# A change to a kernel

A Trainium2 kernel in raw Bass. Each change is traced through the code before it is run; then its result is given, and at the end why.

## The inputs

From the reference program:

~~~python
D_MODEL = 2048
BATCH = 1
SEQ = 256
DEPTH = 1
D_CONV = 512
N_CONV_GROUPS = 4
D_ATT = 1024
N_HEADS = 8
HEAD_DIM = 128
D_CFM = 512
N_CFM_GROUPS = 4
D_MIX = D_CONV + D_ATT + D_CFM
D_IN = 3 * D_CONV + 3 * D_ATT + 2 * D_CFM
SHORT_CONV_W = 3
CFM_CONV_W = 31
MOBA_BLOCK = 256
MOBA_TOPK = 3
Q_CHUNK = 64
N_GROUPS = 4
EXPERTS_PER_GROUP = 8
N_EXPERTS = N_GROUPS * EXPERTS_PER_GROUP
TOPK_IN_GROUP = 2
D_EXPERT = 512
ROW_BLOCK = 128
EPS = 1e-6
NEG = -1e30
kernel_name = 'hymba_parallel_conv_moba_conformer_hmoe'
_drawn_inputs = setup_inputs
def setup_inputs(seed: int = 0) -> dict:
    key = jax.random.key(seed)
    ks = jax.random.split(key, 20)
    L, D = DEPTH, D_MODEL
    def nrm(k, shape, scale):
        return jax.random.normal(k, shape, jnp.float32) * scale
    return {
        'x': nrm(ks[0], (BATCH, SEQ, D), 1.0),
        'norm1_g': 1.0 + nrm(ks[1], (L, D), 0.01),
        'w_in': nrm(ks[2], (L, D, D_IN), D ** -0.5),
        'conv_a_w': nrm(ks[3], (L, SHORT_CONV_W, D_CONV), SHORT_CONV_W ** -0.5),
        'conv_c_w': nrm(ks[4], (L, CFM_CONV_W, D_CFM), CFM_CONV_W ** -0.5),
        'conv_c_b': nrm(ks[5], (L, D_CFM), 0.01),
        'ln_c_g': 1.0 + nrm(ks[6], (L, D_CFM), 0.01),
        'ln_c_b': nrm(ks[7], (L, D_CFM), 0.01),
        'w_out': nrm(ks[8], (L, D_MIX, D), D_MIX ** -0.5),
        'norm2_g': 1.0 + nrm(ks[9], (L, D), 0.01),
        'router_g_w': nrm(ks[10], (L, D, N_GROUPS), D ** -0.5),
        'router_g_b': nrm(ks[11], (L, N_GROUPS), 0.01),
        'router_e_w': nrm(ks[12], (L, D, N_EXPERTS), D ** -0.5),
        'router_e_b': nrm(ks[13], (L, N_EXPERTS), 0.01),
        'w_gate': nrm(ks[14], (L, N_EXPERTS, D, D_EXPERT), D ** -0.5),
        'w_up': nrm(ks[15], (L, N_EXPERTS, D, D_EXPERT), D ** -0.5),
        'w_down': nrm(ks[16], (L, N_EXPERTS, D_EXPERT, D), D_EXPERT ** -0.5),
        'final_g': 1.0 + nrm(ks[17], (D,), 0.01),
    }
def setup_inputs(seed=0):
    import zlib
    import numpy as np
    out = dict(_drawn_inputs(seed))
    spreads = {}
    factors = {'norm1_g': 2.909,
     'conv_c_b': 3.441,
     'ln_c_g': 14.004,
     'ln_c_b': 49.054,
     'norm2_g': 3.218,
     'router_g_b': 8.883,
     'router_e_b': 19.693,
     'final_g': 180.779}
    for name, (base, spread) in spreads.items():
        noise = np.random.default_rng([zlib.crc32(name.encode()), seed]).standard_normal(out[name].shape)
        drawn = base * np.exp(spread * noise) if base else spread * noise
        out[name] = __import__('jax').numpy.asarray(drawn.astype(out[name].dtype))
    for name, factor in factors.items():
        out[name] = (out[name] * factor).astype(out[name].dtype)
    return out
~~~

## The kernel

This version passes the check below. Parts that the changes do not touch are left out, as marked.

~~~python
from contextlib import ExitStack
import concourse.bass as bass
from concourse import mybir
ALU = mybir.AluOpType
ACT = mybir.ActivationFunctionType
AX = mybir.AxisListType
F32 = mybir.dt.float32
F32R = mybir.dt.float32r
BF16 = mybir.dt.bfloat16
I32 = mybir.dt.int32
U32 = mybir.dt.uint32
P = 128
S = 256
T = S // P
D = 2048
C = D // P
NB = 512
J = NB // P
# ... lines 19 to 22 left out
E = GROUPS * PER_GROUP
SLOTS = 2 * S
W_ROWS = 64
OVER = SLOTS // W_ROWS - 1
HD = D // 2
EPS = 1e-6
STAGES = 4
CM = C // STAGES
PARTS = 3
CW = C * NB // STAGES
MASKED = -3.0e33
COL_BG, COL_CG, COL_XV, COL_Q, COL_K, COL_V, COL_A, COL_GATE = 0, 512, 1024, 1536, 2560, 3584, 4608, 5120
FIRST_BLOCKS = [COL_A, COL_GATE, COL_CG, COL_XV, COL_BG]
N_FIRST = len(FIRST_BLOCKS)
N_HALVES = N_HEADS // HALF_HEADS
OUT_BLOCK0 = N_FIRST + 3 * N_HALVES
MOE_BLOCK0 = OUT_BLOCK0 + D // NB
QUARTERS = 4
BLOCKS = D // NB
PIECES = 6
RING = 9
EARLY = 7
FIRST_LOADS = EARLY
TURN = (7, 8, 0, 1, 2, 3, 4, 5, 6)
HALVED = (7, 8, 9, 10, 11, 12, 15, 16)
CROWD_SLOTS = (0, 1, 2, 6, 7, 8)
FINAL_SLOT = 3
ROUND = 3
# ... lines 51 to 57 stand in the diff
ROUNDS = (E - 1) // ROUND
assert MOE_BLOCK0 % 3 == 0 and PARTS == 3 and C % STAGES == 0
R_WA, R_WC = 0, TAPS_A
R_CB = R_WC + TAPS_C
R_LG, R_LB = R_CB + 1, R_CB + 2
N_PAR = R_LB + 1
def hybrid_moe_program(nc, a, out):
    with ExitStack() as ctx:
        def sb(name, shape, dt=F32):
            return ctx.enter_context(nc.sbuf_tensor(name, shape, dt))
        def sem(name):
            return ctx.enter_context(nc.semaphore(name))
        x_tok = sb("x_tok", [P, T, D])
        with ExitStack() as early:
            bias_d = early.enter_context(nc.sbuf_tensor("bias_d", [P, 3 * P], F32))
            rstdT = early.enter_context(nc.sbuf_tensor("rstdT", [P, S], F32))
            parT = early.enter_context(nc.sbuf_tensor("parT", [P, J, N_PAR], F32))
            rw = early.enter_context(nc.sbuf_tensor("rw", [P, C, RW], F32))
        pick = sb("pick", [P, T, SLOTS], F32R)
        starts = sb("starts", [P, E + OVER + 1])
        counts = sb("counts", [P, E + OVER])
        over = sb("over", [P, 4, E])
        gate_part = sb("gate_part", [P, T, E])
        mine = sb("mine", [P, 2, T, E])
        masked = sb("masked", [P, T, E])
        with ExitStack() as early:
            h_both = early.enter_context(nc.sbuf_tensor("h_both", [P, C * 2 * S], F32R))
            stage = [early.enter_context(nc.sbuf_tensor(f"stage{m}", [P, CW], F32)) for m in range(STAGES)]
            w_hi = [early.enter_context(nc.sbuf_tensor(f"w_hi{i}", [P, CW], F32R)) for i in range(PARTS)]
            w_lo = [early.enter_context(nc.sbuf_tensor(f"w_lo{i}", [P, CW], F32R)) for i in range(PARTS)]
        ring = [sb(f"ring{k}", [P, PIECE]) for k in range(EARLY)]
        ZC = S + TAPS_A - 1
        HCW = S + TAPS_C - 1
        Q0, K0, V0 = 0, HALF_HEADS * S, 2 * HALF_HEADS * S
        CV0 = V0 + T * NB
# ... lines 93 to 100 left out
        def u3(at, a_, b_, pat="p (a b) -> p a b"):
            return zone_u[:, at:at + a_ * b_].rearrange(pat, a=a_)
# ... lines 103 to 121 left out
        sq_out = (pick[:, 0, :], rows_now[:, :])
        win_t = sb("win", [P, C * W_ROWS])
        win = win_t[:, :].rearrange("p (c n) -> p c n", c=C)
        xT = win_t[:, :].rearrange("p (t n) -> p t n", t=T)
        y_rows = sb("y_rows", [P, HD])
        ident = sb("ident", [P, P])
        warm = sb("warm", [1, 1])
        ones = sb("ones", [P, P])
        before = sb("before", [P, P])
        g1 = sb("g1", [P, C])
        g2 = sb("g2", [P, C])
        g2r = sb("g2r", [P, BLOCKS, J])
        rbias = sb("rbias", [P, RW])
        small = sb("small", [P, 72])
        lg = sb("lg", [P, T, RW])
        gmax = sb("gmax", [P, T, GW])
        emax = sb("emax", [P, T, GW])
        gidx = sb("gidx", [P, T, GW], U32)
# ... lines 140 to 147 stand in the diff
        root_of = sb("root_of", [P, T, E + OVER])
        root_row = sb("root_row", [P, 16])[:, 0:1]
        pos = sb("pos", [P, T, E])
        crowd_mask = sb("crowd_mask", [P, E])
        crowd_now = sb("crowd_now", [P, T, E])
        crowd_kept = sb("crowd_kept", [P, T])
        sq_final = sb("sq_final", [P, T, D // NB])
        ramp = sb("ramp", [P, E])
        iota_row = sb("iota_row", [P, SLOTS])
        grp_of = sb("grp_of", [P, E])
        ones_b = sb("ones_b", [P, P], BF16)
        before_b = sb("before_b", [P, P], BF16)
        from_b = sb("from_b", [P, P], BF16)
        iota_win = sb("iota_win", [P, 2 * W_ROWS])
        start_i = sb("start_i", [1, E + OVER + 1], I32)
        over_i = sb("over_i", [1, 2 * OVER], I32)
        with ExitStack() as mixers:
            y_hi, y_lo = (mixers.enter_context(nc.sbuf_tensor(n, [P, C * S], F32R)) for n in ("y_hi", "y_lo"))
        ring += [zone_u[:, k * PIECE:(k + 1) * PIECE] for k in range(RING - EARLY)]
        final_w = ring[FINAL_SLOT][:, 0:D]
# ... lines 168 to 170 left out
        yT_hi, yT_lo = (z[:, :].rearrange("p (c s) -> p c s", c=C) for z in (y_hi, y_lo))
        def x_of(z, t, c):
            return x_split[:, z, t, c // CM, c % CM, :]
        def x_block(z, t, b):
            return x_split[:, z, t, :, :, b * NB // C:(b + 1) * NB // C]
        def x_rows(t, b):
            return x_tok[:, t, b * NB:(b + 1) * NB].rearrange("p (k q c) -> p q c k", q=QUARTERS, c=CM)
        bank = [ctx.enter_context(nc.psum_tensor(f"bank{i}", [P, NB], F32)) for i in range(8)]
# ... lines 179 to 181 left out
        w_loaded = [sem(f"w_loaded{m}") for m in range(STAGES)]
        hi_made = sem("hi_made")
        lo_made = sem("lo_made")
        used = sem("used")
        consts = sem("consts")
        pads = sem("pads")
        rw_ready = sem("rw_ready")
# ... lines 189 to 194 stand in the diff
        gates_exp = sem("gates_exp")
        index_ready = sem("index_ready")
        places_done = sem("places_done")
        sums_done = sem("sums_done")
        places_saved = sem("places_saved")
# ... lines 200 to 207 left out
        sq_made = sem("sq_made")
        warm_set = sem("warm_set")
        mean_sq = sem("mean_sq")
        root = sem("root")
        h_ready = sem("h_ready")
# ... lines 213 to 246 left out
        mixed_added = sem("mixed_added")
# ... lines 248 to 274 left out
        fin_root = sem("fin_root")
        fin_ready = sem("fin_ready")
        stored = sem("stored")
        def col(i, n=1):
            return small[:, i:i + n]
# ... lines 280 to 286 stand in the diff
        UPPER = slice(W_ROWS, 2 * W_ROWS)
        FINAL_PARTS = tuple((t, slice(lo, hi)) for t, lo, hi in ((0, 0, D // 2), (0, D // 2, D), (1, 0, D // 2),
                                                                 (1, D // 2, D)))
        FIRST_CONSTS, MASK_CONSTS, ROUTE_CONSTS = 2, 4, 9
        ROUTER_LOADS, RW_STEPS = 16 * 6, 2
        w_in = a["w_in"][0].rearrange("(p c) n -> p c n", c=C)
        w_out = a["w_out"][0].rearrange("(c p) n -> p c n", p=P)
        def chunk(n):
            return n + 1
        def columns(w, c0):
            return [w[:, m * CM:(m + 1) * CM, bass.ds(c0, NB)] for m in range(STAGES)]
        def expert_pieces(e):
            gate, up, down = (a[n][0][bass.ds(e, 1)].rearrange("e (p x) n -> p (e x n)", p=P)
                              for n in ("w_gate", "w_up", "w_down"))
            half = [slice(h * PIECE, (h + 1) * PIECE) for h in range(2)]
            return [w[:, at] for at in half for w in (gate, up)] + [down[:, at] for at in half]
        HALF = (slice(0, PART), slice(PART, PIECE))
        def piece_at(e, k):
# ... lines 305 to 307 left out
            turn, at = divmod(n - FIRST_LOADS, RING)
# ... lines 309 to 312 left out
        def load(sp, b, chunks):
            for m, src in enumerate(chunks):
                if not (isinstance(b, int) and b == 0):
                    sp.wait_ge(lo_made, chunk(4 * b + (m - 4)))
                dst = stage[m][:, :]
                if len(src.shape) == 3:
                    dst = dst.rearrange("p (c n) -> p c n", c=CM)
                sp.dma_start(dst, src).then_inc(w_loaded[m], 16)
        def split_hi(act, b, br, m):
            act.wait_ge(w_loaded[m], b * 16 + 16)
            if not (isinstance(b, int) and 4 * b + m < PARTS):
                act.wait_ge(used, chunk(4 * b + (m - PARTS)))
            nc.scalar.activation(w_hi[(br + m) % PARTS][:, :], stage[m][:, :], ACT.Copy).then_inc(hi_made, 1)
        def split_lo(dve, b, br, m):
            i = (br + m) % PARTS
            dve.wait_ge(hi_made, chunk(4 * b + m))
# ... lines 329 to 332 left out
        SCORE_BANK, TURN_BANK, OUT_BANK = (6, 7, 0, 1), (2, 3, 6, 7), (4, 5, 0, 1)
        SORT_BANK, GROUP = (1, 3, 6, 2, 7, 5), 4
        MEAN_BANK, VAR_BANK, MIXED_BANK = 6, 2, (2, 0)
# ... lines 336 to 338 left out
        def _(sp):
            for t in range(T):
                sp.dma_start(x_tok[:, t, :], a["x"][0, t * P:(t + 1) * P, :]).then_inc(x_loaded[t], 16)
# ... lines 342 to 345 left out
            for n, c0 in enumerate(FIRST_BLOCKS):
                load(sp, n, columns(w_in, c0))
                if n == 0:
                    sp.dma_start(g2[:, :], a["norm2_g"][0].rearrange("(p c) -> p c", c=C)).then_inc(router_loaded, 16)
                    sp.dma_start(g2r[:, :, :], a["norm2_g"][0].rearrange("(b p j) -> p b j", b=BLOCKS, j=J)).then_inc(router_loaded, 16)
                    sp.dma_start(rg.rearrange("p (b g) -> p b g", b=BLOCKS),
                                 a["router_g_w"][0].rearrange("(b p j) g -> p b (j g)", b=BLOCKS, j=J)).then_inc(router_loaded, 16)
                    sp.dma_start(re.rearrange("p (b g) -> p b g", b=BLOCKS),
                                 a["router_e_w"][0].rearrange("(b p j) g -> p b (j g)", b=BLOCKS, j=J)).then_inc(router_loaded, 16)
                    sp.dma_start(rbias[:, 0:GROUPS], a["router_g_b"].broadcast_to([P, GROUPS])).then_inc(router_loaded, 16)
                    sp.dma_start(rbias[:, GW:], a["router_e_b"].broadcast_to([P, E])).then_inc(router_loaded, 16)
# ... lines 357 to 363 left out
            for b in range(BLOCKS):
                load(sp, OUT_BLOCK0 + b, columns(w_out, b * NB))
                if b == 1:
                    sp.wait_ge(used, chunk(4 * OUT_BLOCK0 - 1))
# ... lines 368 to 371 left out
            sp.wait_ge(lo_made, chunk(LAST_OUT + 1))
            load_piece(slot_of(0, gate_last), first[gate_last])
            sp.wait_ge(lo_made, chunk(LAST_OUT + 3))
            load_piece(slot_of(0, up_last), first[up_last])
            sp.wait_ge(used, chunk(LAST_OUT + 2))
            load_piece(slot_of(0, down_first), first[down_first])
            sp.wait_ge(used, chunk(LAST_OUT + 3))
# ... lines 379 to 392 left out
            for k in (up_first, gate_last):
                for h in range(2):
                    sp.wait_ge(sorted_done, CM * (2 * (k == gate_last) + h + 1))
# ... lines 396 to 437 left out
            for j in range(J):
                k, at = down_first + j // 2, HALF[j % 2]
# ... lines 440 to 506 left out
        def _(act):
# ... lines 508 to 515 left out
            for t in range(T):
                act.wait_ge(x_loaded[t], 16)
                nc.scalar.activation(h_tok[:, t, :], x_tok[:, t, :], ACT.Square, accum_out=SS[:, t:t + 1]).then_inc(sum_sq, 1)
            act.wait_ge(mean_sq, 1)
            nc.scalar.activation(RT_, MS, ACT.Sqrt).then_inc(root, 1)
# ... lines 521 to 537 left out
            def a_out():
                act.wait_ge(pads, 2)
                act.wait_ge(used, chunk(3))
                for j in range(J):
                    nc.scalar.activation(hcT[:, j, TAPS_C - 1:HCW], bank[j][:, S:], ACT.Copy).then_inc(proj_act, 1)
            def gate_out():
                act.wait_ge(used, chunk(7))
                for j in range(J):
                    nc.scalar.activation(tmpT[:, j, :], bank[4 + j][:, S:], ACT.Copy).then_inc(proj_act, 1)
# ... lines 547 to 549 left out
            def cg_out():
                act.wait_ge(used, chunk(11))
                for j in range(J):
                    nc.scalar.activation(zT[:, j, TAPS_A - 1:ZC], bank[j][:, S:], ACT.Copy).then_inc(proj_act, 1)
            def xv_out():
                act.wait_ge(used, chunk(15))
                for j in range(J):
                    nc.scalar.activation(xvT[:, j, :], bank[4 + j][:, S:], ACT.Copy).then_inc(proj_act, 1)
# ... lines 558 to 561 left out
            act.wait_ge(used, chunk(19))
            for j in range(J):
                nc.scalar.activation(bgT[:, j, :], bank[j][:, S:], ACT.Copy).then_inc(proj_act, 1)
            for j in range(J):
                act.wait_ge(y_f32, j + 1)
                nc.scalar.activation(yT_hi[:, j, :], tmpT[:, j, :], ACT.Copy).then_inc(y_hi_made, 1)
            for f in range(N_HALVES):
# ... lines 569 to 573 left out
                act.wait_ge(used, chunk(4 * b0 + 3))
                for j in range(J):
                    nc.scalar.activation(qT[:, j, :], bank[4 + j][:, S:], ACT.Copy, scale=float(P) ** -0.5).then_inc(proj_act, 1)
# ... lines 577 to 580 left out
                act.wait_ge(used, chunk(4 * b0 + 7))
                for j in range(J):
                    nc.scalar.activation(kT[:, j, :], bank[j][:, S:], ACT.Copy).then_inc(proj_act, 1)
# ... lines 584 to 589 left out
                for h in range(HALF_HEADS):
                    act.wait_ge(neg_max, g + (h + 1))
                    for lo, hi, i in ((0, P, 2 * h), (P, 3 * P, 2 * h + 1)):
                        nc.scalar.activation(logits[:, h, lo:hi], logits[:, h, lo:hi], ACT.Exp, bias=NMAX[:, i:i + 1],
                                             accum_out=ESUM[:, i:i + 1]).then_inc(exps, 1)
                split_hi(act, b0 + 3, nb, 0)
                if f == N_HALVES - 1:
                    act.wait_ge(ln_eps, 1)
                    nc.scalar.activation(rstdT[:, :], rstdT[:, :], ACT.Sqrt).then_inc(ln_root, 1)
                split_hi(act, b0 + 3, nb, 1)
                act.wait_ge(used, chunk(4 * b0 + 11))
                for t in range(T):
                    nc.scalar.activation(v_tok[:, t, :], bank[4 + t][:, :], ACT.Copy).then_inc(proj_act, 1)
                for h in range(HALF_HEADS):
                    act.wait_ge(probs_turned, g + (h + 1))
                    nc.scalar.activation(logits[:, h, :], bank[TURN_BANK[h]][:, 0:SOFT], ACT.Copy).then_inc(probsT_ready, 1)
                for h in range(HALF_HEADS):
                    act.wait_ge(att_out, g + (h + 1))
                    nc.scalar.activation(yT_hi[:, bass.ds(g + (J + h), 1), :].rearrange("p a s -> p (a s)"),
                                         bank[OUT_BANK[h]][:, 0:S], ACT.Copy).then_inc(y_hi_made, 1)
# ... lines 610 to 614 left out
            for j in range(J):
                act.wait_ge(ln_out, j + 1)
                nc.scalar.activation(yT_hi[:, 3 * J + j, :], cvT[:, j, :], ACT.Copy).then_inc(y_hi_made, 1)
            split_hi(act, OUT_BLOCK0, OUT_BLOCK0 % 3, 3)
            nc.scalar.activation(warm[:, :], warm[:, :], ACT.Sqrt)
            def squares(b, t):
                act.wait_ge(mixed_added, T * b + t + 1)
                if b > 0:
                    act.wait_ge(sq_made, T * (b - 1) + t + 1)
                nc.scalar.activation(sq_out[t], x_tok[:, t, b * NB:(b + 1) * NB],
                                     ACT.Square, accum_out=sq_parts[:, t, b:b + 1]).then_inc(sq_made, 1)
            def rows_hi(b, t):
                act.wait_ge(mixed_added, T * b + t + 1)
                nc.scalar.activation(x_block(0, t, b), x_rows(t, b), ACT.Copy).then_inc(x_hi_made, 1)
            def turned_out(b):
                act.wait_ge(x_turned, T * b + 1)
                nc.scalar.activation(xT[:, 0, :], bank[4][:, :], ACT.Copy).then_inc(xT_act, 1)
            for b in range(1, BLOCKS):
                split_block(OUT_BLOCK0 + b, (OUT_BLOCK0 + b) % 3, nothing)
                turned_out(b - 1)
                for t in range(T):
# ... lines 636 to 646 stand in the diff
                nc.scalar.activation(gexp[:, t, :], lg[:, t, 0:GW], ACT.Exp, bias=NEG_GM[:, t:t + 1],
                                     accum_out=GSUM[:, t:t + 1]).then_inc(gates_exp, 1)
            nc.scalar.activation(Q2, DIFF, ACT.Exp).then_inc(gates_exp, 1)
            act.wait_ge(router_loaded, ROUTER_LOADS)
            nc.scalar.activation(warm[:, :], warm[:, :], ACT.Silu)
            def window(t):
                first = act.value_load(start_i[0:1, bass.ds(t, 1)], min_val=0, max_val=SLOTS)
                nc.scalar.activation(win, x_sorted_from(first), ACT.Copy).then_inc(win_ready, 1)
            def silu_rows(t):
                act.wait_ge(root_made, t + 1)
                act.wait_ge(in_used, QUARTERS * t + QUARTERS)
                nc.scalar.activation(silu_g[:, :], bank[0][0:W_ROWS, :], ACT.Silu,
                                     scale=root_row[0:W_ROWS, :]).then_inc(silu_done, 1)
            def turned_rows(t):
# ... lines 661 to 663 left out
                nc.scalar.activation(gatesT[:, :], bank[4][:, 0:T * P], ACT.Copy).then_inc(gatesT_ready, 1)
                act.wait_ge(down_used, J * t + J)
                nc.scalar.activation(y_rows[:, 0:NB], bank[4][:, :], ACT.Copy).then_inc(y_act, 1)
# ... lines 667 to 689 left out
            with act.If(flag > 0):
# ... lines 691 to 693 left out
                act.wait_ge(returned, RETURNS * (E + OVER) + RETURNS // 2)
            def final_squares(t, i):
                n = BACK_ORDER[i]
                act.wait_ge(returned, RETURNS * (E - 1) + RETURNS // 2 + t * (D // NB) + i + 1)
                nc.scalar.activation(zone_u[:, (4 * t + n) * NB:(4 * t + n + 1) * NB], x_tok[:, t, n * NB:(n + 1) * NB],
                                     ACT.Square, accum_out=sq_final[:, t, n:n + 1]).then_inc(fin_squared, 1)
            def final_root(t):
                act.wait_ge(fin_ms, t + 1)
                nc.scalar.activation(RT_[:, t:t + 1], MS[:, t:t + 1], ACT.Sqrt).then_inc(fin_root, 1)
# ... lines 703 to 710 left out
        def _(dve):
# ... lines 712 to 717 left out
            def rstd_of(n):
                dve.wait_ge(sum_sq, 2 * n)
                V.tensor_scalar(MS, SS, 1.0 / D, EPS, ALU.mult, ALU.add).then_inc(mean_sq, 1)
                dve.wait_ge(root, n)
# ... lines 722 to 724 left out
            for t in range(T):
                V.tensor_scalar(h_tok[:, t, :], x_tok[:, t, :], RSTD[:, t:t + 1], None, ALU.mult).then_inc(h_ready, 1)
# ... lines 727 to 742 left out
            def summed(n, j, at, former, scale=1.0):
                dve.wait_ge(proj_act, former + j + 1)
                V.scalar_tensor_tensor(at, bank[4 * (n % 2) + j][:, 0:S], scale, at, ALU.mult, ALU.add).then_inc(proj_sum, 1)
# ... lines 746 to 764 left out
            def taps(first, last):
                with dve.Fori(first, last) as i:
                    for j in range(J):
                        dve.wait_ge(conv_tap, i * J + (j + 1 - J))
                        V.scalar_tensor_tensor(cvT[:, j, :], hcT[:, j, bass.ds(i, S)], parT[:, j, bass.ds(i + R_WC, 1)],
                                               cvT[:, j, :], ALU.mult, ALU.add).then_inc(conv_tap, 1)
# ... lines 771 to 808 left out
            for j in range(J):
                dve.wait_ge(y_hi_made, j + 1)
                V.tensor_tensor(yT_lo[:, j, :], tmpT[:, j, :], yT_hi[:, j, :].bitcast(F32), ALU.subtract).then_inc(ya_ready, 1)
# ... lines 812 to 815 left out
            for f in range(N_HALVES):
# ... lines 817 to 849 left out
                if f == N_HALVES - 1:
                    dve.wait_ge(ln_mean, 1)
                    for j in range(J):
                        V.scalar_tensor_tensor(cvT[:, j, :], bank[MEAN_BANK][:, 0:S], -1.0 / NB, cvT[:, j, :], ALU.mult,
                                               ALU.add).then_inc(ln_centred, 1)
# ... lines 855 to 857 left out
                if f == N_HALVES - 1:
                    dve.wait_ge(ln_var, 1)
                    V.tensor_scalar(rstdT[:, :], bank[VAR_BANK][:, 0:S], 1.0 / NB, EPS, ALU.mult, ALU.add).then_inc(ln_eps, 1)
# ... lines 861 to 868 left out
                if f == N_HALVES - 1:
                    dve.wait_ge(ln_root, 1)
                    link(V.reciprocal(rstdT[:, :], rstdT[:, :]))
                    for j in range(J):
                        V.tensor_tensor(cvT[:, j, :], cvT[:, j, :], rstdT[:, :], ALU.mult).then_inc(ln_scaled, 1)
                for h in range(HALF_HEADS):
                    dve.wait_ge(y_hi_made, g + (J + h + 1))
                    at = bass.ds(g + (J + h), 1)
                    V.tensor_tensor(yT_lo[:, at, :].rearrange("p a s -> p (a s)"), bank[OUT_BANK[h]][:, 0:S],
                                    yT_hi[:, at, :].bitcast(F32).rearrange("p a s -> p (a s)"),
                                    ALU.subtract).then_inc(att_copied, 1)
                split_lo(dve, b0 + 3, nb, 2)
            for j in range(J):
                dve.wait_ge(y_hi_made, J + N_HEADS + j + 1)
# ... lines 883 to 893 stand in the diff
            def rows_lo(b, t):
                dve.wait_ge(x_hi_made, T * b + t + 1)
                V.tensor_tensor(x_block(1, t, b), x_rows(t, b), x_block(0, t, b).bitcast(F32),
                                ALU.subtract).then_inc(x_lo_made, 1)
            def former_block(b, m):
                if m == 0 and b >= 2:
                    for t in range(T):
                        rows_lo(b - 2, t)
                if m == 1:
                    add_mixed(b - 1)
            for b in range(1, BLOCKS):
                split_block(OUT_BLOCK0 + b, (OUT_BLOCK0 + b) % 3, lambda m: former_block(b, m))
# ... lines 906 to 912 stand in the diff
                ins.then_inc(route_step, 1)
# ... lines 914 to 976 stand in the diff
                    n[t] = did(V.scalar_tensor_tensor(mine[:, k, t, :], iota_row[:, 0:E], choice(t, k), bank[4 + t][:, 0:E],
                                                      ALU.is_equal, ALU.mult, accum_out=SLOT[:, k * T + t:k * T + t + 1]))
                after(n[t])
                n[t] = did(V.tensor_scalar(pick[:, t, :], iota_row[:, :], SLOT[:, t:t + 1], None, ALU.is_equal))
                after(n[t])
                V.scalar_tensor_tensor(pick[:, t, :], iota_row[:, :], SLOT[:, T + t:T + t + 1],
                                       pick[:, t, :].bitcast(F32), ALU.is_equal, ALU.add).then_inc(pick_ready, 1)
            rows_lo(BLOCKS - 1, 1)
# ... lines 985 to 995 left out
            a1 = did(V.tensor_copy(starts[:, 0:E], s33[:, 0:E]))
# ... lines 997 to 1038 left out
            def made_roots(t):
                dve.wait_ge(gates_turned, t + 1)
                V.tensor_reduce(root_row[:, :], bank[4][:, 0:T * P], AX.X, ALU.add).then_inc(root_made, 1)
            def return_rows(t, h, banks):
                for i, n in enumerate(BACK_ORDER):
                    dve.wait_ge(scattered, RETURNS * t + (4 * h + i + 1))
                    at = x_tok[:, h, n * NB:(n + 1) * NB]
                    V.scalar_tensor_tensor(at, bank[banks[n]][:, :], gate_of[:, h, bass.ds(t, 1)], at, ALU.mult,
                                           ALU.add).then_inc(returned, 1)
# ... lines 1048 to 1058 left out
            def upper_rows(t):
# ... lines 1060 to 1062 left out
                V.tensor_copy(y_rows[:, NB:HD], bank[5][:, :]).then_inc(y_dve, 1)
# ... lines 1064 to 1069 left out
            a1 = did(V.tensor_scalar(SHARE2, Q2, 1.0, None, ALU.add))
            after(a1)
            a1 = did(V.tensor_tensor(SHARE2, SHARE2, GSUM, ALU.mult))
            after(a1)
            a1 = did(V.reciprocal(SHARE1, SHARE2))
            after(a1)
            a1 = did(V.tensor_tensor(SHARE1, SHARE1, RT_, ALU.mult))
            after(a1)
            a1 = did(V.tensor_tensor(SHARE2, SHARE1, Q2, ALU.mult))
# ... lines 1079 to 1110 left out
            with dve.If(flag > 0):
                mask, now, kept = crowd_mask[:, :], crowd_now[:, :, :], crowd_kept[:, :]
                for i in range(OVER):
                    crowd_link(V.tensor_scalar(mask, ramp[:, :], KOV[:, i:i + 1], None, ALU.is_equal))
                    every = mask.unsqueeze(1).broadcast_to([P, T, E])
# ... lines 1116 to 1130 left out
            def final_mean(t):
                dve.wait_ge(fin_squared, (D // NB) * (t + 1))
                link(V.tensor_reduce(SS[:, t:t + 1], sq_final[:, t, :], AX.X, ALU.add))
                V.tensor_scalar(MS[:, t:t + 1], SS[:, t:t + 1], 1.0 / D, EPS, ALU.mult, ALU.add).then_inc(fin_ms, 1)
# ... lines 1135 to 1144 left out
        def _(pe):
            M = nc.tensor
# ... lines 1147 to 1162 left out
            pe.wait_ge(h_ready, T)
            turn_all()
            def parts(b, br, m):
                pe.wait_ge(lo_made, chunk(4 * b + m))
                i = (br + m) % PARTS
                return w_hi[i][:, :], w_lo[i][:, :]
            def products(dst, pairs, start, stop):
                for i, (stationary, moving) in enumerate(pairs):
                    ins = M.matmul(dst, stationary, moving, start=start and i == 0, stop=stop and i == 2)
                return ins
            def channels(b, br, banks, before_chunk=None):
                for m in range(STAGES):
                    if before_chunk is not None:
                        before_chunk(m)
                    hi, lo = parts(b, br, m)
                    for j in range(J):
                        for i in range(CM):
                            c, at = m * CM + i, slice(i * NB + j * P, i * NB + (j + 1) * P)
                            both = h_both[:, c * 2 * S:(c + 1) * 2 * S]
                            if c < C - 1:
                                M.matmul(banks[j][:, :], hi[:, at], both, start=(c == 0), stop=False)
                                ins = M.matmul(banks[j][:, 0:S], lo[:, at], hT_hi[:, c, :], start=False, stop=False)
                            else:
# ... lines 1186 to 1202 stand in the diff
            for b in range(N_FIRST):
                if b in (2, 3, 4):
                    pe.wait_ge(proj_sum, J * (b - 1))
                channels(b, b % 3, bank[4 * (b % 2):4 * (b % 2) + 4], turned_chunks if b == 0 else None)
            pe.wait_ge(proj_sum, 4 * J)
            for f in range(N_HALVES):
# ... lines 1209 to 1223 left out
                def all_scores(m):
# ... lines 1225 to 1231 left out
                    for h in range(HALF_HEADS):
                        dst = bank[SCORE_BANK[h]]
                        M.matmul(dst[:, 0:P], qT[:, h, 0:P], kT[:, h, 0:P], start=True, stop=True)
                        M.matmul(dst[:, P:SOFT], qT[:, h, P:S], kT[:, h, :], start=True, stop=True).then_inc(scores, 1)
# ... lines 1236 to 1243 left out
                for h in range(HALF_HEADS):
                    pe.wait_ge(probs_ready, g + (h + 1))
                    for i in range(3):
                        ins = M.transpose(bank[TURN_BANK[h]][:, i * P:(i + 1) * P], logits[:, h, i * P:(i + 1) * P], ident[:, :])
                    ins.then_inc(probs_turned, 1)
                pe.wait_ge(proj_act, pa + (2 * J + T))
                for h in range(HALF_HEADS):
                    pe.wait_ge(probsT_ready, g + (h + 1))
                    dst, hd = bank[OUT_BANK[h]], slice(h * P, (h + 1) * P)
                    M.matmul(dst[:, 0:P], v_tok[:, 0, hd], logits[:, h, 0:P], start=True, stop=True)
                    M.matmul(dst[:, P:S], v_tok[:, 0, hd], logits[:, h, P:2 * P], start=True, stop=False)
                    M.matmul(dst[:, P:S], v_tok[:, 1, hd], logits[:, h, 2 * P:SOFT], start=False, stop=True).then_inc(att_out, 1)
            def mixers_done(m):
                if m == 0:
                    pe.wait_ge(ya_ready, J)
                if m == 1:
                    pe.wait_ge(att_copied, HALF_HEADS + HALF_HEADS)
                if m == 2:
# ... lines 1262 to 1308 stand in the diff
            def sort_part(c, t, z):
                last = t == T - 1 and z == 1
                ins = M.matmul(bank[SORT_BANK[c % len(SORT_BANK)]][:, :], x_of(z, t, c), pick[:, t, :],
                               start=(t == 0 and z == 0), stop=last)
                if last:
                    ins.then_inc(sorted_done, 1)
            def first_group():
                for t in range(T):
                    pe.wait_ge(pick_ready, t + 1)
                    for z in range(2):
                        pe.wait_ge(x_lo_made if z else x_hi_made, T * (BLOCKS - 1) + t + 1)
# ... lines 1320 to 1330 left out
            def gate_up(t, q, gate, up, rows_of):
                half = (q % 2) * PART
                for i in range(C // QUARTERS):
                    c, at = q * (C // QUARTERS) + i, slice(half + i * NB, half + (i + 1) * NB)
# ... lines 1335 to 1353 left out
            def down(t, first, last, arrived):
# ... lines 1355 to 1358 left out
                for j in range(J):
                    arrived(j)
                    for n in range(2):
                        for upper in range(2):
                            at = (j % 2) * PART + (2 * upper + n) * NB
# ... lines 1364 to 1367 left out
            def scatter(t, h, banks):
# ... lines 1369 to 1371 left out
                for n in BACK_ORDER:
                    rows_at = UPPER if n >= 2 else slice(0, W_ROWS)
                    at = (n % 2) * NB
# ... lines 1375 to 1394 left out
            def first_expert(q):
                pe.wait_ge(sorted_dve, CM // 2 * (q + 1))
                pe.wait_ge(sorted_act, CM // 2 * (q + 1))
# ... lines 1398 to 1492 left out
~~~

## The check

Each version is built for the chip and then run in the instruction-level simulator with its race detector on. The run must end, and the outputs must be finite and agree with the reference within bounds. A version can fail by a data race, a semaphore race, a deadlock, NaN or inf, wrong values, a read of memory that it has not written, or a refusal by the build. The simulator fills memory that was never written with NaN and refuses most reads of bytes that still belong to an earlier tile. The race detector takes semaphore waits and drains, with what follows from them, as order. Queue order serves between TensorE's matmuls and transposes, except in the row-tile case below; on another engine it does not order a compute instruction's write after an earlier compute instruction's read, whatever the distance. It also counts as data races, when nothing orders them, two engines on one PSUM bank and 32-partition quadrant, reads included; two matmuls from different row tiles of one tiling mode into one bank and quadrant; and two Pool instructions in which different Q7 cores both read or both write the same 16 partitions, the cores being counted from each operand's start partition. A wait on an engine's compute instruction covers its earlier compute instructions. Most reads of SBUF or PSUM bytes last written under another tensor's name are refused, padding included.

## Change 1, to the kernel above

~~~diff
--- before.py
+++ after.py
@@ -51,7 +51,7 @@
 PIECE = C * NB // 2
 PART = PIECE // 2
 HC = C // 2
-KEEP_ROUTE, KEEP_PICK = 30, 24
+KEEP_ROUTE, KEEP_PICK = 20, 24
 GW = 8
 RW = GW + E
 RETURNS = 2 * BLOCKS
@@ -140,8 +140,7 @@
         eidx = sb("eidx", [P, T, GW], U32)
         gexp = sb("gexp", [P, T, GW])
         sq_parts = sb("sq_parts", [P, T, BLOCKS])
-        below = sb("below", [P, T, E + 1])
-        index = sb("index", [P, T, E + 1], BF16)
+        index = sb("index", [P, T, 2, E + 1], BF16)
         s33 = sb("s33", [P, E + 1])
         rank = sb("rank", [P, T, E + OVER])
         gate_of = sb("gate_of", [P, T, E + OVER])
@@ -189,6 +188,8 @@
         x_turned = sem("x_turned")
         xT_act = sem("xT_act")
         xT_dve = sem("xT_dve")
+        xT_half = sem("xT_half")
+        mixed_first = sem("mixed_first")
         scored = sem("scored")
         route_step = sem("route_step")
         gates_in = sem("gates_in")
@@ -280,7 +281,6 @@
         SS, MS, RT_, RSTD = col(0, 2), col(2, 2), col(4, 2), col(6, 2)
         NMAX, ESUM, ERCP, MAX = (small[:, 8 * i:8 * i + 8] for i in range(1, 5))
         NEG_GM, DIFF, GSUM, Q2, SHARE1, SHARE2 = (col(20 + 2 * i, 2) for i in range(6))
-        GRP = col(32, 2)
         CHOICE = small[:, 34:38]
         SLOT = small[:, 48:52]
         KOV, NONE = small[:, 52:52 + OVER], small[:, 52 + OVER:52 + 2 * OVER]
@@ -636,11 +636,16 @@
                     squares(b - 1, t)
                 for t in range(T):
                     rows_hi(b - 1, t)
+            def root_of_tile(t):
+                act.wait_ge(mean_sq, 1 + t + 1)
+                nc.scalar.activation(RT_[:, t:t + 1], MS[:, t:t + 1], ACT.Sqrt).then_inc(root, 1)
             rows_hi(BLOCKS - 1, 0)
+            root_of_tile(0)
             turned_out(BLOCKS - 1)
             squares(BLOCKS - 1, 1)
-            act.wait_ge(mean_sq, 2)
-            nc.scalar.activation(RT_, MS, ACT.Sqrt).then_inc(root, 1)
+            act.wait_ge(x_turned, T * (BLOCKS - 1) + 2)
+            nc.scalar.activation(xT[:, 1, 0:NB // 2], bank[5][:, 0:NB // 2], ACT.Copy).then_inc(xT_half, 1)
+            root_of_tile(1)
             rows_hi(BLOCKS - 1, 1)
             act.wait_ge(gates_in, 2)
             for t in range(T):
@@ -883,11 +888,13 @@
                 V.tensor_tensor(yT_lo[:, 3 * J + j, :], cvT[:, j, :], yT_hi[:, 3 * J + j, :].bitcast(F32),
                                 ALU.subtract).then_inc(yc_ready, 1)
             split_lo(dve, OUT_BLOCK0, OUT_BLOCK0 % 3, 3)
+            def add_tile(b, t):
+                at = x_tok[:, t, b * NB:(b + 1) * NB]
+                V.tensor_tensor(at, at, bank[MIXED_BANK[b % 2] + t][:, :], ALU.add).then_inc(mixed_added, 1)
             def add_mixed(b):
                 dve.wait_ge(used, chunk(4 * (OUT_BLOCK0 + b) + 3))
                 for t in range(T):
-                    at = x_tok[:, t, b * NB:(b + 1) * NB]
-                    V.tensor_tensor(at, at, bank[MIXED_BANK[b % 2] + t][:, :], ALU.add).then_inc(mixed_added, 1)
+                    add_tile(b, t)
             def turned_out(b):
                 dve.wait_ge(x_turned, T * b + T)
                 V.tensor_copy(xT[:, 1, :], bank[5][:, :]).then_inc(xT_dve, 1)
@@ -906,7 +913,6 @@
                 turned_out(b - 1)
             for t in range(T):
                 rows_lo(BLOCKS - 2, t)
-            add_mixed(BLOCKS - 1)
             route = [0]
             def did(ins):
                 route[0] += 1
@@ -914,63 +920,88 @@
                 return route[0]
             def after(n):
                 dve.wait_ge(route_step, n)
-            dve.wait_ge(sq_made, T * (BLOCKS - 2) + 1)
-            dve.wait_ge(mixed_added, T * (BLOCKS - 1) + 1)
-            last = x_tok[:, 0, (BLOCKS - 1) * NB:]
-            squared = did(V.scalar_tensor_tensor(sq_out[0], last, 1.0, last, ALU.mult, ALU.mult,
-                                                 accum_out=sq_parts[:, 0, BLOCKS - 1:BLOCKS]))
-            turned_out(BLOCKS - 1)
-            dve.wait_ge(sq_made, T * BLOCKS - 1)
-            after(squared)
-            after(did(V.tensor_reduce(SS, sq_parts[:, :, :], AX.X, ALU.add)))
-            V.tensor_scalar(MS, SS, 1.0 / D, EPS, ALU.mult, ALU.add).then_inc(mean_sq, 1)
-            dve.wait_ge(root, 2)
-            V.reciprocal(RSTD, RT_).then_inc(h_ready, 1)
-            dve.wait_ge(h_ready, T + 1)
+            LAST = BLOCKS - 1
+            def mean_of_tile(t):
+                after(did(V.tensor_reduce(SS[:, t:t + 1], sq_parts[:, t, :], AX.X, ALU.add)))
+                V.tensor_scalar(MS[:, t:t + 1], SS[:, t:t + 1], 1.0 / D, EPS, ALU.mult, ALU.add).then_inc(mean_sq, 1)
+            def root_of_tile(t):
+                dve.wait_ge(root, 1 + t + 1)
+                V.reciprocal(RSTD[:, t:t + 1], RT_[:, t:t + 1]).then_inc(h_ready, 1)
+            def logits_of(t):
+                dve.wait_ge(h_ready, T + t + 1)
+                dve.wait_ge(scored, T * LAST + t + 1)
+                return did(V.scalar_tensor_tensor(lg[:, t, :], bank[6 + t][:, 0:RW], RSTD[:, t:t + 1], rbias[:, :],
+                                                  ALU.mult, ALU.add))
+            def group_max(t):
+                return did(V.max(gmax[:, t, :], lg[:, t, 0:GW]))
+            def group_index(t):
+                return did(V.max_index(gidx[:, t, :], gmax[:, t, :], lg[:, t, 0:GW]))
+            def other_group(t):
+                return did(V.tensor_tensor(masked[:, t, :], grp_of[:, :], gidx[:, t, 0:1].broadcast_to([P, E]), ALU.not_equal))
+            def mask_others(t):
+                return did(V.scalar_tensor_tensor(masked[:, t, :], masked[:, t, :], MASKED, lg[:, t, GW:], ALU.mult, ALU.add))
+            def expert_max(t):
+                return did(V.max(emax[:, t, :], masked[:, t, :]))
+            def expert_index(t):
+                return did(V.max_index(eidx[:, t, :], emax[:, t, :], masked[:, t, :]))
+            def mark_later(t):
+                every = iota_row[:, 0:E + 1].unsqueeze(1).broadcast_to([P, 2, E + 1])
+                V.tensor_tensor(index[:, t, :, :], every, eidx[:, t, 0:2].unsqueeze(2).broadcast_to([P, 2, E + 1]),
+                                ALU.is_gt).then_inc(index_ready, 1)
+            dve.wait_ge(mixed_first, 1)
+            add_tile(LAST, 0)
+            dve.wait_ge(sq_made, T * (LAST - 1) + 1)
+            dve.wait_ge(mixed_added, T * LAST + 1)
+            last = x_tok[:, 0, LAST * NB:]
+            after(did(V.scalar_tensor_tensor(sq_out[0], last, 1.0, last, ALU.mult, ALU.mult, accum_out=sq_parts[:, 0, LAST:])))
+            mean_of_tile(0)
+            rows_lo(LAST, 0)
+            root_of_tile(0)
+            dve.wait_ge(used, chunk(4 * (OUT_BLOCK0 + LAST) + 3))
+            add_tile(LAST, 1)
             dve.wait_ge(consts, ROUTE_CONSTS)
             dve.wait_ge(router_loaded, ROUTER_LOADS)
             dve.wait_ge(rw_ready, RW_STEPS)
+            a0 = logits_of(0)
+            dve.wait_ge(sq_made, T * BLOCKS - 1)
+            mean_of_tile(1)
+            after(a0)
+            a0 = group_max(0)
+            dve.wait_ge(x_turned, T * LAST + 3)
+            V.tensor_copy(xT[:, 1, NB // 2:], bank[5][:, NB // 2:]).then_inc(xT_dve, 1)
+            after(a0)
+            a0 = group_index(0)
+            root_of_tile(1)
+            after(a0)
+            a0 = other_group(0)
+            after(a0)
+            a0 = mask_others(0)
+            after(a0)
+            a0 = expert_max(0)
+            a1 = logits_of(1)
+            after(a1)
+            a1 = group_max(1)
+            a0 = expert_index(0)
+            after(a1)
+            a1 = group_index(1)
+            after(a1)
+            a1 = other_group(1)
+            mark_later(0)
+            after(a1)
+            a1 = mask_others(1)
+            after(a1)
+            a1 = expert_max(1)
+            after(a1)
+            a1 = expert_index(1)
+            after(a1)
+            mark_later(1)
             n = [0] * T
-            for t in range(T):
-                dve.wait_ge(scored, T * (BLOCKS - 1) + t + 1)
-                n[t] = did(V.scalar_tensor_tensor(lg[:, t, :], bank[6 + t][:, 0:RW], RSTD[:, t:t + 1], rbias[:, :],
-                                                  ALU.mult, ALU.add))
-            for t in range(T):
-                after(n[t])
-                n[t] = did(V.max(gmax[:, t, :], lg[:, t, 0:GW]))
-            for t in range(T):
-                after(n[t])
-                n[t] = did(V.max_index(gidx[:, t, :], gmax[:, t, :], lg[:, t, 0:GW]))
-            for t in range(T):
-                after(n[t])
-                n[t] = did(V.tensor_copy(GRP[:, t:t + 1], gidx[:, t, 0:1]))
-            for t in range(T):
-                after(n[t])
-                n[t] = did(V.tensor_scalar(masked[:, t, :], grp_of[:, :], GRP[:, t:t + 1], MASKED, ALU.not_equal, ALU.mult))
-            for t in range(T):
-                after(n[t])
-                n[t] = did(V.tensor_tensor(masked[:, t, :], masked[:, t, :], lg[:, t, GW:], ALU.add))
-            for t in range(T):
-                after(n[t])
-                n[t] = did(V.max(emax[:, t, :], masked[:, t, :]))
-            for t in range(T):
-                after(n[t])
-                n[t] = did(V.max_index(eidx[:, t, :], emax[:, t, :], masked[:, t, :]))
-            for t in range(T):
-                after(n[t])
-                n[t] = did(V.tensor_copy(CHOICE[:, 2 * t:2 * t + 2], eidx[:, t, 0:2]))
+            chosen = did(V.tensor_copy(CHOICE.rearrange("p (t k) -> p t k", t=T), eidx[:, :, 0:2]))
             def choice(t, k):
                 return CHOICE[:, 2 * t + k:2 * t + k + 1]
-            for t in range(T):
-                after(n[t])
-                n[t] = did(V.tensor_scalar(below[:, t, :], iota_row[:, 0:E + 1], choice(t, 0), None, ALU.is_gt))
-            for t in range(T):
-                after(n[t])
-                V.scalar_tensor_tensor(index[:, t, :], iota_row[:, 0:E + 1], choice(t, 1), below[:, t, :], ALU.is_gt,
-                                       ALU.add).then_inc(index_ready, 1)
             V.tensor_scalar(NEG_GM, gmax[:, :, 0], -1.0, None, ALU.mult).then_inc(gates_in, 1)
             V.tensor_tensor(DIFF, emax[:, :, 1], emax[:, :, 0], ALU.subtract).then_inc(gates_in, 1)
-            rows_lo(BLOCKS - 1, 0)
+            after(chosen)
             for t in range(T):
                 dve.wait_ge(places_done, t + 1)
                 for k in range(2):
@@ -1186,17 +1217,21 @@
                                 M.matmul(banks[j][:, 0:S], lo[:, at], hT_hi[:, c, :], start=False, stop=False)
                                 ins = M.matmul(banks[j][:, :], hi[:, at], both, start=False, stop=True)
                     ins.then_inc(used, 1)
-            def rows(b, br, banks, left_hi, left_lo, before_chunk=None):
+            def rows(b, br, banks, left_hi, left_lo, before_chunk=None, by_tile=None):
                 for m in range(STAGES):
                     if before_chunk is not None:
                         before_chunk(m)
                     hi, lo = parts(b, br, m)
-                    for i in range(CM):
-                        c, at = m * CM + i, slice(i * NB, (i + 1) * NB)
-                        for t, dst in enumerate(banks):
-                            tt = slice(t * P, (t + 1) * P)
-                            ins = products(dst[:, :], ((left_hi[:, c, tt], hi[:, at]), (left_hi[:, c, tt], lo[:, at]),
-                                                       (left_lo[:, c, tt], hi[:, at])), c == 0, c == C - 1)
+                    if by_tile is None or m < STAGES - 1:
+                        order = [(i, t) for i in range(CM) for t in range(T)]
+                    else:
+                        order = [(i, t) for t in range(T) for i in range(CM)]
+                    for i, t in order:
+                        c, at, tt = m * CM + i, slice(i * NB, (i + 1) * NB), slice(t * P, (t + 1) * P)
+                        ins = products(banks[t][:, :], ((left_hi[:, c, tt], hi[:, at]), (left_hi[:, c, tt], lo[:, at]),
+                                                        (left_lo[:, c, tt], hi[:, at])), c == 0, c == C - 1)
+                        if by_tile is not None and m == STAGES - 1:
+                            by_tile(i, t, ins)
                     ins.then_inc(used, 1)
             def turned_chunks(m):
                 pe.wait_ge(turned_dve, (m + 1) * CM // 2)
@@ -1262,47 +1297,64 @@
                     pe.wait_ge(att_copied, HALF_HEADS + N_HEADS)
                 if m == 3:
                     pe.wait_ge(yc_ready, J)
-            def turn_block(b):
-                x_j = [x_tok[:, t, b * NB:(b + 1) * NB].rearrange("p (k j) -> p j k", j=J) for t in range(T)]
-                for t in range(T):
-                    pe.wait_ge(mixed_added, T * b + t + 1)
-                    for j in range(J):
-                        ins = M.transpose(bank[4 + t][:, j * P:(j + 1) * P], x_j[t][:, j, :], ident[:, :])
-                    ins.then_inc(x_turned, 1)
-            def score_block(b):
+            def turn_tile(b, t):
+                x_j = x_tok[:, t, b * NB:(b + 1) * NB].rearrange("p (k j) -> p j k", j=J)
+                pe.wait_ge(mixed_added, T * b + t + 1)
+                for j in range(J):
+                    ins = M.transpose(bank[4 + t][:, j * P:(j + 1) * P], x_j[:, j, :], ident[:, :])
+                    if b == BLOCKS - 1 and t == T - 1 and j == 1:
+                        ins.then_inc(x_turned, 1)
+                ins.then_inc(x_turned, 1)
+            def score_tile(b, t):
                 pe.wait_ge(rw_ready, RW_STEPS)
-                for t in range(T):
+                if b == BLOCKS - 1 and t == T - 1:
+                    pe.wait_ge(xT_half, 1)
+                else:
                     pe.wait_ge(xT_dve if t else xT_act, b + 1)
-                    for j in range(J):
-                        ins = M.matmul(bank[6 + t][:, 0:RW], xT[:, t, j * P:(j + 1) * P], rw[:, b * J + j, :],
-                                       start=(b == 0 and j == 0), stop=(b == BLOCKS - 1 and j == J - 1))
-                    ins.then_inc(scored, 1)
+                for j in range(J):
+                    if b == BLOCKS - 1 and t == T - 1 and j == 2:
+                        pe.wait_ge(xT_dve, b + 1)
+                    ins = M.matmul(bank[6 + t][:, 0:RW], xT[:, t, j * P:(j + 1) * P], rw[:, b * J + j, :],
+                                   start=(b == 0 and j == 0), stop=(b == BLOCKS - 1 and j == J - 1))
+                ins.then_inc(scored, 1)
+            def first_tile_out(i, t, ins):
+                if t == 0 and i == CM - 1:
+                    ins.then_inc(mixed_first, 1)
+                if t == 1 and i == 1:
+                    turn_tile(BLOCKS - 1, 0)
             for i in range(BLOCKS):
                 b = OUT_BLOCK0 + i
                 def former_block(m):
                     if m == 2:
-                        turn_block(i - 1)
+                        for t in range(T):
+                            turn_tile(i - 1, t)
                     if m == 3:
-                        score_block(i - 1)
+                        for t in range(T):
+                            score_tile(i - 1, t)
                 if i >= 2:
                     pe.wait_ge(mixed_added, T * (i - 1))
                 at = MIXED_BANK[i % 2]
-                rows(b, b % 3, bank[at:at + 2], yT_hi, yT_lo, former_block if i else mixers_done)
-            turn_block(BLOCKS - 1)
-            score_block(BLOCKS - 1)
+                rows(b, b % 3, bank[at:at + 2], yT_hi, yT_lo, former_block if i else mixers_done,
+                     first_tile_out if i == BLOCKS - 1 else None)
+            score_tile(BLOCKS - 1, 0)
+            turn_tile(BLOCKS - 1, 1)
+            score_tile(BLOCKS - 1, 1)
             pe.wait_ge(consts, ROUTE_CONSTS)
             for i in range(KEEP_ROUTE):
                 M.matmul(bank[0][:, 0:P], ones_b[:, :], before_b[:, :], start=True, stop=True)
             pe.wait_ge(index_ready, T)
             for t in range(T):
                 dst = bank[4 + t][:, 0:E]
-                later = index[:, t, 1:]
-                M.matmul(dst, before_b[:, :], later, start=True, stop=False)
-                M.matmul(dst, from_b[:, :], index[:, t, 0:E], start=False, stop=False)
-                other = index[:, 1, 0:E] if t == 0 else index[:, 0, 1:]
-                M.matmul(dst, ones_b[:, :], other, start=False, stop=True).then_inc(places_done, 1)
+                for k in range(2):
+                    M.matmul(dst, before_b[:, :], index[:, t, k, 1:], start=(k == 0), stop=False)
+                    M.matmul(dst, from_b[:, :], index[:, t, k, 0:E], start=False, stop=False)
+                    other = index[:, 1, k, 0:E] if t == 0 else index[:, 0, k, 1:]
+                    ins = M.matmul(dst, ones_b[:, :], other, start=False, stop=(k == 1))
+                ins.then_inc(places_done, 1)
             for t in range(T):
-                ins = M.matmul(bank[7][:, 0:E + 1], ones_b[:, :], index[:, t, :], start=(t == 0), stop=(t == T - 1))
+                for k in range(2):
+                    ins = M.matmul(bank[7][:, 0:E + 1], ones_b[:, :], index[:, t, k, :], start=(t == 0 and k == 0),
+                                   stop=(t == T - 1 and k == 1))
             ins.then_inc(sums_done, 1)
             for i in range(KEEP_PICK):
                 M.matmul(bank[0][:, 0:P], ones_b[:, :], before_b[:, :], start=True, stop=True)
~~~

### Trace

1. The diff, in order.
- `KEEP_ROUTE` goes from 30 to 20: filler matmuls into bank 0.
- `below` is removed; `index` becomes `[P, T, 2, E + 1]` BF16.
- New semaphores `xT_half` and `mixed_first`; the `GRP` columns are dropped.
- ScalarE: one root per tile. A new copy takes `bank[5][:, 0:NB // 2]` to `xT[:, 1, 0:NB // 2]`.
- VectorE: `add_tile` is split out. The last block's mean, root, logits and choices are interleaved per tile. The copy of bank 5 is cut to its upper half.
- TensorE `rows`: the last chunk goes tile by tile, with a callback.
- TensorE `turn_tile` and `score_tile`: an extra `x_turned` increment after `j == 1` and split waits. Places and sums now run over k.

2. Filler and space. Bank 0 held tile 0 of the last block (`MIXED_BANK[1]` is 0). Its reader is `add_tile(LAST, 0)`, which makes `mixed_added` 7. `turn_tile(3, 0)` waits for 7 before the filler in queue order, so 20 trips are as safe as 30. `below` and the old `index` took 264 + 132 bytes and the new `index` takes 264, so space falls.

3. The tile-ordered last chunk. For i = 3, m = 3, the order is t = 0 with i = 0..3, then t = 1 with i = 0..3. Start and stop still follow c == 0 and c == 15. `mixed_first` rises on the last product into bank 0 (c = 15). VectorE then reads bank 0 while TensorE writes bank 1, so the banks differ. Does the wait in `turn_tile(3, 0)`, placed after t = 1, i = 1, deadlock? It needs `mixed_added` 7, from `add_tile(LAST, 0)`, which needs only `mixed_first` and VectorE's earlier work. That work includes the split of all chunks, `turned_out(2)` (x_turned 6, from m == 2 of this block) and `rows_lo(2, t)`, and none of it depends on the rest of chunk 3. It closes.

4. Bank 4 reuse. `turn_tile(3, 0)` writes bank 4, last read by ScalarE's `turned_out(2)`, which raises `xT_act` to 3. `score_tile(2, 0)` waits for `xT_act` 3 earlier on TensorE (m == 3, before the chunk). It closes.

5. `x_turned` counts. Blocks 0 to 2 give 6. `turn_tile(3, 0)` gives 7. `turn_tile(3, 1)` gives 8 after j = 1 and 9 after j = 3. ScalarE's `turned_out(3)` waits for 7, the new copy for 8, VectorE's copy for `T * LAST + 3` = 9. All increments come from TensorE in order, so the numbers mean what they seem to.

6. What runs during the new ScalarE copy? TensorE issues, for t = 1:
`ins = M.transpose(bank[4 + t][:, j * P:(j + 1) * P], x_j[:, j, :], ident[:, :])`
with the `j == 1` increment between j = 1 and j = 2. No wait follows before j = 2 and j = 3, which write columns 256 to 511 of bank 5 on all 128 partitions. ScalarE, released by
`act.wait_ge(x_turned, T * (BLOCKS - 1) + 2)`
reads columns 0 to 255 of bank 5, also on all partitions. The columns are disjoint, but the bank and all four quadrants are shared. Does anything order the j = 2, 3 writes against that read? TensorE's next wait concerning this copy is `pe.wait_ge(xT_half, 1)` in `score_tile(3, 1)`, after the transposes. ScalarE does not wait for 9. Neither side is ordered. The Trainium skill's PSUM page states that a collision goes by bank and quadrant, with disjoint columns of one bank still colliding, and that the hardware does not arbitrate. One bank holds 512 fp32 values, so the two halves of bank 5 are not separate banks. This suspicion stays open as a fault.

7. The same bank from the other reader. VectorE runs
`V.tensor_copy(xT[:, 1, NB // 2:], bank[5][:, NB // 2:])`
after x_turned 9. Against ScalarE's read of the lower half, VectorE's preceding waits are `sq_made` 7 and its own `route_step` values. `sq_made` 7 comes from `squares(3, 1)`, issued on ScalarE before the new copy, so it says nothing of the copy. VectorE does not wait on `xT_half`. Two engines read bank 5 with no order between them, and the check counts reads as well.

8. Per-tile means. `sq_made` 5 covers `squares(2, 0)`; VectorE writes `sq_parts[:, 0, 3:]` itself and waits by `after`. `mean_of_tile(0)` makes `mean_sq` 2; ScalarE's `root_of_tile(0)` waits for 2 and makes `root` 2; VectorE waits for 2; `h_ready` becomes 3 and `logits_of(0)` waits for 3. Tile 1 gives 3, 3 and 4. ScalarE's `root_of_tile(0)` stands before `turned_out(3)`, but VectorE's `mean_of_tile(0)` needs neither. No cycle.

9. Logits and score banks. `logits_of(0)` reads bank 6 after `scored` 7, which `score_tile(3, 0)` raises; TensorE then writes bank 7 in `score_tile(3, 1)`. Different banks. `logits_of(1)` waits for `scored` 8.

10. The interleaved choices. `expert_max(0)` is a0, then `logits_of(1)` is a1; `after(a1)` also covers a0, since `route_step` counts in issue order. `expert_index(0)` comes next and is followed by `group_index(1)`, whose `after` precedes `mark_later(0)`, so `eidx[:, 0, :]` has landed. `expert_index(1)` is waited on before `mark_later(1)` and `chosen`. `after(chosen)` precedes the first read of `CHOICE`. `mark_later` writes every element of `index` for both k, and TensorE waits for `index_ready` T = 2.

11. Places. With `is_gt` marks per k, the sum over k equals the former `index`. Each bank 4 + t opens with start at k = 0 and closes at k = 1. Bank 4's last reader, ScalarE's `turned_out(3)`, raises `xT_act` to 4, for which `score_tile(3, 0)` waits. Bank 5's readers are covered by `xT_half` and `xT_dve` in `score_tile(3, 1)`. Bank 7 is read by `logits_of(1)` before `index_ready`. These close.

12. Weighing. The arithmetic and counts hold and no wait cycle appears. The printed lines leave bank 5 shared without order between TensorE's transposes j = 2, 3 and ScalarE's half copy, and again between ScalarE and VectorE. The missing order does not depend on the schedule, and the detector looks for order, not for luck. The forecast is a data race on PSUM bank 5, met first at ScalarE's half copy.

Verdict before the run: it fails with a data race (chance of passing: 4 in 100).

### Result

The version failed with a data race.

~~~text
PsumBankConflict: PSUM bank conflict (core 0): Activation READ(bank5) and the earlier PE WRITE(bank5) both use PSUM bank 5, partitions 0-31, and nothing orders them: the earlier instruction is PE instruction #1896 and engine Activation is only synchronized with PE instructions through #1894.
Prior Instruction I-5116 :  PE Matmult out=[dt.float32@bank5_set+384:[[512, 128], [1, 128]]] in=[dt.float32@ident_set:[[128, 128], [1, 128]], dt.float32@x_tok_set+3587:[[4096, 128], [4, 128]]] start_tensor_calc=True stop_tensor_calc=True is_transpose=True tile_size=(128, 128) tile_position=(0, 0)  update:S[x_turned]++1
Current Instruction I-939 : ACT Activation wait:S[x_turned]>=8 out=[dt.float32@win_set+512:[[1024, 128], [1, 256]]] in=[dt.float32@bank5_set:[[512, 128], [1, 256]], 0, 1, 0] func=ActivationFunctionType.Copy  update:S[xT_half]++1
~~~

## Trying a fix

Step 6 found it: PE #1896, the j = 3 transpose at `bank5_set+384`, is unordered against ScalarE's copy after `x_turned` 8, synchronized through #1894. Step 7's second reader is the same slip. The upper half needs its own bank; `MIXED_BANK[0]`, bank 2, is free.

~~~diff
--- before.py
+++ after.py
@@ -969,5 +969,5 @@
             a0 = group_max(0)
             dve.wait_ge(x_turned, T * LAST + 3)
-            V.tensor_copy(xT[:, 1, NB // 2:], bank[5][:, NB // 2:]).then_inc(xT_dve, 1)
+            V.tensor_copy(xT[:, 1, NB // 2:], bank[MIXED_BANK[0]][:, NB // 2:]).then_inc(xT_dve, 1)
             after(a0)
             a0 = group_index(0)
@@ -1302,5 +1302,7 @@
                 pe.wait_ge(mixed_added, T * b + t + 1)
                 for j in range(J):
-                    ins = M.transpose(bank[4 + t][:, j * P:(j + 1) * P], x_j[:, j, :], ident[:, :])
+                    apart = b == BLOCKS - 1 and t == T - 1 and j >= 2
+                    dst = bank[MIXED_BANK[0] if apart else 4 + t]
+                    ins = M.transpose(dst[:, j * P:(j + 1) * P], x_j[:, j, :], ident[:, :])
                     if b == BLOCKS - 1 and t == T - 1 and j == 1:
                         ins.then_inc(x_turned, 1)
~~~

ScalarE reads bank 5 while TensorE writes and VectorE reads bank 2. Bank 2's last sum was read by `add_tile(2, 0)`, whose `mixed_added` 5 TensorE awaited in `turn_tile(2, 0)`. Its next printed writer, the sort, follows the `xT_dve` 4 wait. No count or space changes. The remaining risk is a left-out use of bank 2 or a second fault hidden in the interleaved routing; neither shows in the printed lines. Chance of passing: 88 in 100.

The patched version failed with a data race.

~~~text
RaceCondition: Single-core race (core 0)
WRITE(masked) without proper synchronization with prior op READ(rw) which is PE instruction #1900, but this WRITE is only synchronized with PE instructions through #1896.
Prior Instruction I-5123 :  PE Matmult out=[dt.float32@bank7_set:[[512, 128], [1, 40]]] in=[dt.float32@rw_set+600:[[640, 128], [1, 40]], dt.float32@win_set+896:[[1024, 128], [1, 128]]] start_tensor_calc=False stop_tensor_calc=True tile_size=(128, 128) tile_position=(0, 0)  update:S[scored]++1
Current Instruction I-2443 : DVE TensorTensor wait:S[route_step]>=6 out=[dt.float32@masked_set:[[64, 128], [1, 32]]] in=[dt.float32@grp_of_set:[[32, 128], [1, 32]], dt.uint32@gidx_set:[[16, 128], [0, 32]]] op=AluOpType.not_equal  update:S[route_step]++1
~~~

### A second try, on top of the first

The bank 5 fault is gone; a second one that it hid now shows. DVE I-2443 is `other_group(0)`, writing `masked`. PE #1900 is the last matmul of `score_tile(3, 1)`, still reading `rw`, whose scope closes before `masked` is placed. In fp32 words from `bias_d`, `rw` ends at 384 + 256 + 148 + 640 = 1428; `pick` to `mine` fill 1024 + 40 + 39 + 128 + 64 + 128 = 1423, so `masked` covers the tail of `rw`, give or take padding. The old loops wrote it after `scored` 8; change 1 writes tile 0 before `logits_of(1)`. A repair must give `masked` bytes outside `rw`. `crowd_now` has the same size and is written only under `flag > 0`, after routing, so trading places keeps the interleaving and every address total.

~~~diff
--- before.py
+++ after.py
@@ -80,5 +80,5 @@
         gate_part = sb("gate_part", [P, T, E])
         mine = sb("mine", [P, 2, T, E])
-        masked = sb("masked", [P, T, E])
+        crowd_now = sb("crowd_now", [P, T, E])
         with ExitStack() as early:
             h_both = early.enter_context(nc.sbuf_tensor("h_both", [P, C * 2 * S], F32R))
@@ -149,5 +149,5 @@
         pos = sb("pos", [P, T, E])
         crowd_mask = sb("crowd_mask", [P, E])
-        crowd_now = sb("crowd_now", [P, T, E])
+        masked = sb("masked", [P, T, E])
         crowd_kept = sb("crowd_kept", [P, T])
         sq_final = sb("sq_final", [P, T, D // NB])
~~~

`masked` now lies in bytes that never belonged to `rw`, so `other_group(0)` may run before the score matmuls end. `crowd_now` takes the old slot and is written after `logits_of(1)`, which waits for `scored` 8. Both hold T * E fp32 values, so no other tensor moves. The other results written early, `lg`, `gmax`, `gidx` and `emax`, are declared outside that region. A third fault in the left-out lines or in later routing remains possible. Chance of passing: 85 in 100.

The patched version passed the check.

The runs bear out both causes: each patch removed its message, and the last version passed; it was not run on a chip. It cures both faults and adds no wait; the half copies and the interleaved routing stay. The first try's "neither shows in the printed lines" is false: the overlap of `masked` and `rw` could be counted there. The second try's "A repair must give `masked` bytes outside `rw`" is too strict: a wait for `scored` 8 before `other_group(0)` would also order that write after the score matmuls. Likewise the upper half of bank 5 did not need its own bank, since waits could have ordered the accesses. That `crowd_now` is written only under `flag > 0` rests partly on left-out lines.

## Why change 1 failed

The check and the Trainium skill's PSUM page give the first rule: two engines that use one bank and quadrant with no order between them can collide, disjoint columns and reads included. Before the change one VectorE copy read the whole of bank 5, after the last transpose.

The second rule is that, where a tensor is placed on bytes of a closed scope, a write to the shared bytes that is meant to follow the use of the earlier tensor must be ordered after the last use of those bytes under that tensor. Formerly the waits for `scored` in front of both logits protected `rw`.

On a chip the first fault could give wrong results: the page says that overlapping accesses raise `PSUM_COLLISION` and that colliding reads mostly get wrong data. The second could overwrite router weights before the matmul reads them. Whether either would overlap in time on a chip was not run.

The trace in hindsight. The forecast was right, and step 6 decided it, naming the bank, both engines and the missing wait. Recounted, `x_turned` 7, 8 and 9, `sq_made` 5 and 7, `scored` 7 and 8, and `h_ready` 3 and 4 agree with the code. Step 7's list of VectorE's preceding waits is incomplete: `root` 2, `used` and `scored` 7, among others, also stand before the copy, but none of them covers ScalarE's half copy. Step 7's second conflict follows from the code, but no run showed it; in the patched version VectorE's half copy reads bank 2.

The trace missed a second fault. Step 2 counted how much space the new tensors take, and step 10 followed the interleaved choices, but neither asked what else lives in the bytes of `masked` once tile 0 is routed before tile 1 is scored. The second run showed it. The patched version, which keeps the interleaving of steps 3 and 8 to 11, met no further fault in the simulator.

To carry over. When a PSUM evacuation is started early on part of a bank, check that the producing engine has no later writes to that same bank and quadrant that no wait orders after the read, and that no second engine reads it without an ordering wait; splitting by columns does not separate them. When a write is moved earlier, check also which earlier tensor shares its bytes and whether the write is still ordered after the last use of those bytes.
